# A change to a kernel

A Trainium2 kernel in Tile for eight cores. Each change is traced through the code before it is run; then its result is given, and at the end why.

## The reference

~~~python
import math
import jax, jax.numpy as jnp
from jax import lax
import numpy as np
D_MODEL = 2048
BATCH = 1
SEQ = 512
DEPTH = 1
CHUNK = 64
CONV_WIDTH = D_MODEL
CONV_K = 3
SSM_WIDTH = D_MODEL // 2
SSM_GROUP = 16
SSM_GROUPS = SSM_WIDTH // SSM_GROUP
SSM_STATE = 64
DT_MIN = 0.001
DT_MAX = 0.1
RMS_EPS = 1e-6
_SIZES = (CONV_WIDTH, CONV_WIDTH, CONV_WIDTH, CONV_WIDTH,
          SSM_WIDTH, SSM_WIDTH,
          D_MODEL, D_MODEL)
N_IN = int(sum(_SIZES))
SPLITS = tuple(int(s) for s in np.cumsum(_SIZES)[:-1])
kernel_name = "hybrid_conv_s5_gated_encoder"
def rmsnorm(x, g):
    x32 = x.astype(jnp.float32)
    y = x32 * lax.rsqrt(jnp.mean(x32 * x32, axis=-1, keepdims=True) + RMS_EPS)
    return (y * g.astype(jnp.float32)).astype(x.dtype)
def causal_depthwise_conv(v, w):
    L = v.shape[1]
    vp = jnp.pad(v, ((0, 0), (CONV_K - 1, 0), (0, 0)))
    out = w[0] * vp[:, 0:L]
    for k in range(1, CONV_K):
        out = out + w[k] * vp[:, k:k + L]
    return out
def s5_scan(u, a_re, a_im, log_dt, b_re, b_im, c_re, c_im, d_skip):
    bsz, L, _ = u.shape
    f32 = jnp.float32
    ug = u.astype(f32).reshape(bsz, L, SSM_GROUPS, SSM_GROUP)
    lam = lax.complex(a_re.astype(f32), a_im.astype(f32))
    dt = jnp.exp(log_dt.astype(f32))[:, None]
    lam_bar = jnp.exp(lam * dt)
    b = lax.complex(b_re.astype(f32), b_im.astype(f32))
    b_bar = ((lam_bar - 1.0) / lam)[..., None] * b
    bu = jnp.einsum('gpc,blgc->blgp', b_bar, ug.astype(jnp.complex64))
    a = jnp.broadcast_to(lam_bar, bu.shape)
    def combine(e1, e2):
        a1, h1 = e1
        a2, h2 = e2
        return a1 * a2, a2 * h1 + h2
    _, h = lax.associative_scan(combine, (a, bu), axis=1)
    c = lax.complex(c_re.astype(f32), c_im.astype(f32))
    y = jnp.einsum('gcp,blgp->blgc', c, h).real + d_skip.astype(f32) * ug
    return y.reshape(bsz, L, SSM_WIDTH)
def hybrid_layer(x, norm_g, w_in, conv_w, w_out_a, a_re, a_im, log_dt, b_re, b_im,
                 c_re, c_im, d_skip, w_glu, b_glu, w_out_b, w_o):
    h = rmsnorm(x, norm_g)
    proj = jnp.einsum('bld,dn->bln', h, w_in)
    v, bg, cg, za, u, zb, ga, gb = jnp.split(proj, SPLITS, axis=-1)
    ya = bg * causal_depthwise_conv(cg * v, conv_w)
    ya = jnp.einsum('blc,cd->bld', ya * jax.nn.silu(za), w_out_a)
    yb = jax.nn.gelu(s5_scan(u, a_re, a_im, log_dt, b_re, b_im, c_re, c_im, d_skip))
    yb = yb * jax.nn.sigmoid(jnp.einsum('blc,ce->ble', yb, w_glu.astype(jnp.float32))
                             + b_glu.astype(jnp.float32))
    yb = yb.astype(x.dtype)
    yb = jnp.einsum('blc,cd->bld', yb * jax.nn.silu(zb), w_out_b)
    m = jax.nn.sigmoid(ga) * ya + jax.nn.sigmoid(gb) * yb
    return x + jnp.einsum('bld,de->ble', m, w_o)
def setup_float32(seed: int = 0) -> dict:
    key = jax.random.key(0)
    ks = jax.random.split(key, 20)
    f32 = jnp.float32
    n = lambda k, shape, s: jax.random.normal(k, shape, f32) * s
    res_scale = 1.0 / math.sqrt(2.0 * DEPTH)
    G, P, c = SSM_GROUPS, SSM_STATE, SSM_GROUP
    a_im_base = math.pi * jnp.arange(P, dtype=f32)
    return {
        "x": n(ks[0], (BATCH, SEQ, D_MODEL), 1.0),
        "norm_g": 1.0 + n(ks[1], (DEPTH, D_MODEL), 0.02),
        "w_in": n(ks[2], (DEPTH, D_MODEL, N_IN), D_MODEL ** -0.5),
        "conv_w": n(ks[3], (DEPTH, CONV_K, CONV_WIDTH), CONV_K ** -0.5),
        "w_out_a": n(ks[4], (DEPTH, CONV_WIDTH, D_MODEL), CONV_WIDTH ** -0.5),
        "a_re": -0.5 + n(ks[5], (DEPTH, G, P), 0.01),
        "a_im": a_im_base + n(ks[6], (DEPTH, G, P), 0.01),
        "log_dt": jax.random.uniform(ks[7], (DEPTH, G), f32,
                                     math.log(DT_MIN), math.log(DT_MAX)),
        "b_re": n(ks[8], (DEPTH, G, P, c), (2.0 * c) ** -0.5),
        "b_im": n(ks[9], (DEPTH, G, P, c), (2.0 * c) ** -0.5),
        "c_re": n(ks[10], (DEPTH, G, c, P), (2.0 * P) ** -0.5),
        "c_im": n(ks[11], (DEPTH, G, c, P), (2.0 * P) ** -0.5),
        "d_skip": n(ks[12], (DEPTH, G, c), 1.0),
        "w_glu": n(ks[13], (DEPTH, SSM_WIDTH, SSM_WIDTH), SSM_WIDTH ** -0.5),
        "b_glu": n(ks[14], (DEPTH, SSM_WIDTH), 0.02),
        "w_out_b": n(ks[15], (DEPTH, SSM_WIDTH, D_MODEL), SSM_WIDTH ** -0.5),
        "w_o": n(ks[16], (DEPTH, D_MODEL, D_MODEL), D_MODEL ** -0.5 * res_scale),
        "final_g": 1.0 + n(ks[17], (D_MODEL,), 0.02),
    }
def reference_float32(x, norm_g, w_in, conv_w, w_out_a, a_re, a_im, log_dt, b_re, b_im,
              c_re, c_im, d_skip, w_glu, b_glu, w_out_b, w_o, final_g):
    for i in range(DEPTH):
        x = hybrid_layer(x, norm_g[i], w_in[i], conv_w[i], w_out_a[i], a_re[i], a_im[i],
                         log_dt[i], b_re[i], b_im[i], c_re[i], c_im[i], d_skip[i],
                         w_glu[i], b_glu[i], w_out_b[i], w_o[i])
    return rmsnorm(x, final_g)
_drawn_inputs = setup_float32
def setup_float32(seed=0):
    import zlib
    import numpy as np
    out = dict(_drawn_inputs(seed))
    spreads = {}
    factors = {'norm_g': 5.742,
     'a_re': 64.0,
     'a_im': 64.0,
     'log_dt': 64.0,
     'b_re': 64.0,
     'b_im': 64.0,
     'c_re': 64.0,
     'c_im': 64.0,
     'b_glu': 200.0,
     'final_g': 22.465,
     'd_skip': 4.719,
     'w_glu': 6.535,
     'w_out_b': 4.125}
    for name, (base, spread) in spreads.items():
        noise = np.random.default_rng([zlib.crc32(name.encode()), seed]).standard_normal(out[name].shape)
        drawn = base * np.exp(spread * noise) if base else spread * noise
        out[name] = __import__('jax').numpy.asarray(drawn.astype(out[name].dtype))
    for name, factor in factors.items():
        out[name] = (out[name] * factor).astype(out[name].dtype)
    return out
def setup_inputs():
    return {k: jnp.asarray(v).astype(jnp.bfloat16) for k, v in setup_float32(0).items()}
def reference(**inputs):
    out = reference_float32(**{k: v.astype(jnp.float32) for k, v in inputs.items()})
    return jax.tree.map(lambda v: v.astype(jnp.bfloat16), out)
~~~

## The kernel

This version passes the check below. Parts that the changes do not touch are left out, as marked.

~~~python
import math
import concourse.bass as bass
from concourse import mybir
from concourse.masks import make_identity
from concourse.replica_groups import CoreAddress, get_dma_mask_from_physical, logical_to_physical_core_id
BF = mybir.dt.bfloat16
F32 = mybir.dt.float32
ALU = mybir.AluOpType
ACT = mybir.ActivationFunctionType
PSUM = bass.MemoryType.PSUM
ALL = ("core_a", "core_b", "hbm")
GROUPS = [list(range(8))]
MAGIC = 12582912.0
TWO_PI = 6.2831849
EPS = 1e-6
NL = 6
NP = (16 - NL) // 2
def input_shard_spec():
    return {
        "conv_w": (None, None, ALL),
        "w_out_a": (None, None, ALL),
        "a_re": (None, ALL, None),
        "a_im": (None, ALL, None),
        "log_dt": (None, ALL),
        "b_re": (None, ALL, None, None),
        "b_im": (None, ALL, None, None),
        "c_re": (None, ALL, None, None),
        "c_im": (None, ALL, None, None),
        "d_skip": (None, ALL, None),
# ... lines 30 to 35 stand in the diff
    V, S, P, T = nc.vector, nc.scalar, nc.gpsimd, nc.tensor
# ... lines 37 to 58 stand in the diff
            xv = x.rearrange("(j t) d -> j t d", t=4)
            w_in = ins["w_in"][0].rearrange("(k p) n -> p k n", p=128)
            rows = sb.tile([128, 128], BF, name="rows")
# ... lines 62 to 68 stand in the diff
            wu, wz = wuz[:].rearrange("p (a k) n -> p a (k n)", a=2)[:, 0].rearrange("p (k n) -> p k n", n=128), \
                wuz[:].rearrange("p (a k) n -> p a (k n)", a=2)[:, 1].rearrange("p (k n) -> p k n", n=128)
            V.memset(rows[:], 0.0)
            S.dma_start(out=xl[:, :, 0:256], in_=xv[:, :, 0:256])
            S.dma_start(out=rows[0:16, :], in_=ins["norm_g"][0].rearrange("(k p) -> k p", p=128))
            pid = nc.sync.partition_id()
            nc.sync.dma_start(out=xw, in_=x[bass.ds(pid * 64, 64), :].rearrange("(j t) d -> t j d", t=4))
            def load_x(c):
                return nc.sync.dma_start(out=xl[:, :, c * 256:(c + 1) * 256], in_=xv[:, :, c * 256:(c + 1) * 256])
            def load_a(c):
                ks = slice(c * 4, (c + 1) * 4)
                i1 = nc.sync.dma_start(out=wv[:, ks, :], in_=w_in[:, ks, bass.ds(pid * 256, 256)])
                nc.sync.dma_start(out=wcg[:, ks, :], in_=w_in[:, ks, bass.ds(pid * 256 + 4096, 256)])
                if c == 0:
                    load_x(1)
                    load_x(2)
                nc.sync.dma_start(out=wu[:, ks, :], in_=w_in[:, ks, bass.ds(pid * 128 + 8192, 128)])
                return i1
            load_a(0)
            load_a(1)
            wrm = sb.tile([128, 512], BF, name="yb")
            V.memset(wrm[:], 0.0)
            pw_ = mm.tile([128, 512], F32, name="mt")
            for _ in range(8):
                T.matmul(pw_[:], lhsT=wrm[:, 0:128], rhs=wrm[:], start=True, stop=True)
            idf = sb.tile([128, 128], F32, name="idf")
            make_identity(nc, idf[:])
            idb = sb.tile([128, 128], BF, name="idb")
            V.tensor_copy(out=idb[:], in_=idf[:])
            P.dma_start(out=ldt[32:36, :], in_=ins["log_dt"][0].rearrange("(a b) -> a b", b=2))
            P.dma_start(out=rows[16:20, :], in_=ins["a_re"][0].rearrange("(a b) p -> a (b p)", b=2))
            P.dma_start(out=rows[20:24, :], in_=ins["a_im"][0].rearrange("(a b) p -> a (b p)", b=2))
            P.dma_start(out=rows[24:30, :], in_=ins["conv_w"][0].rearrange("k (i p) -> (k i) p", p=128))
            P.dma_start(out=rows[30:31, :], in_=ins["b_glu"][:, :])
            P.dma_start(out=rows[31:32, :], in_=ins["d_skip"].rearrange("o g c -> o (g c)"))
            Bn = sb.tile([128, 2, 4, 16], BF, name="Bn")
            Cn = sb.tile([128, 2, 2, 64], BF, name="Cn")
            def load_seg(off):
                t = w8.tile([128, 16, 256], BF, name="wseg")
                nc.sync.dma_start(out=t[:], in_=w_in[:, :, bass.ds(pid * 256 + off, 256)])
                return t
            onesf = sb.tile([128, 128], F32, name="onesf")
            V.memset(onesf[:], 1.0)
            mh = sb.tile([128, 4], F32, name="mh")
            V.memset(mh[:], -0.5)
            epsc = sb.tile([128, 1], F32, name="epsc")
            V.memset(epsc[:], EPS)
            hpi = sb.tile([128, 1], F32, name="hpi")
            V.memset(hpi[:], TWO_PI / 4)
            sel = sb.tile([128, 128], F32, name="sel")
            for a in range(4):
                pr = slice(a * 32, (a + 1) * 32)
                V.tensor_copy(out=sel[pr, :].rearrange("p (b c) -> p b c", b=4),
                              in_=idf[pr, pr].unsqueeze(1).to_broadcast([32, 4, 32]))
            selb = sb.tile([128, 128], BF, name="selb")
            P.tensor_copy(out=selb[:], in_=sel[:])
# ... lines 125 to 128 left out
            png = aux.tile([128, 128], BF, name="ax")
            T.transpose(png[:, 0:16], rows[0:16, :], idb[0:16, 0:16])
            ng = sb.tile([128, 16], F32, name="ng")
            V.tensor_copy(out=ng[:], in_=png[:, 0:16])
            def xtr(k):
                pt = aux.tile([128, 512], BF, name="ax")
                for i in range(4):
                    T.transpose(pt[:, i * 128:(i + 1) * 128], xl[:, i, k * 128:(k + 1) * 128], idb[:])
                if k % 3 != 2:
                    V.tensor_scalar(out=xT[:, k, :], in0=pt[:], scalar1=ng[:, k:k + 1], scalar2=None, op0=ALU.mult)
                else:
                    S.activation(xT[:, k, :], pt[:], ACT.Copy, scale=ng[:, k:k + 1])
# ... lines 141 to 146 left out
            def s_ssq():
                for i in range(2):
                    jk = wk.tile([128, 2, 512], F32, name="jk")
                    S.activation(jk[0:64].rearrange("p a b -> p (a b)"), xw[:, i * 1024:(i + 1) * 1024], ACT.Square,
                                 accum_out=ssq[:, i:i + 1])
            def s_rstd():
                V.tensor_tensor(out=rst[:], in0=ssq[:, 0:1], in1=ssq[:, 1:2], op=ALU.add)
                V.tensor_scalar(out=rst[:], in0=rst[:], scalar1=1.0 / 2048.0, scalar2=EPS, op0=ALU.mult, op1=ALU.add)
                P.tensor_tensor(out=rst[:], in0=rst[:], in1=mh[0:64, 0:1], op=ALU.pow)
            dgs = sb.tile([128, 64], F32, name="dgs")
            P.memset(dgs[:], 0.0)
            def s_dg():
                V.tensor_scalar(out=dgs[0:64, :], in0=idf[0:64, 0:64], scalar1=rst[:], scalar2=None, op0=ALU.mult)
            def s_rbo():
                prb = aux.tile([128, 64], F32, name="ax")
                T.matmul(prb[:], lhsT=onesf[:], rhs=dgs[:], start=True, stop=True)
                V.tensor_copy(out=rbo[:], in_=prb[:])
                cc.remote_dma_broadcast_einops(rbG[:], rbo[:], remote_sem=cc.sems[10], repeat="R p f -> S p R f")
                cc.wait_inc(cc.sems[10], 16, acquire=[rbG[:]])
            xtr(0)
            s_ssq()
            pxo = aux.tile([128, 16 - NL, 64], BF, name="ax")
            for k in range(NL, 16):
                T.transpose(pxo[:, k - NL], xw[:, k * 128:(k + 1) * 128], idb[0:64, 0:64])
            xtr(1)
            xo_ = sb.tile([128, 2, NP, 64], BF, name="xo_")
            for i in range(2):
                V.tensor_tensor(out=xo_[:, i], in0=pxo[:, i * NP:(i + 1) * NP],
                                in1=ng[:, NL + i * NP:NL + (i + 1) * NP].unsqueeze(2).to_broadcast([128, NP, 64]), op=ALU.mult)
                cc.remote_dma_broadcast_einops(XG[i].rearrange("p r k n -> p r (k n)"), xo_[:, i].rearrange("p k n -> p (k n)"),
                                               remote_sem=cc.sems[8 + i], repeat="R p f -> S p R f")
            for i in range(2):
                cc.wait_inc(cc.sems[8 + i], 16, acquire=[XG[i]])
            s_rstd()
            s_dg()
            def behind_exchange():
                sent = cc.last_trigger
                first = load_a(2)
                tc.add_manual_dep(first.ins, sent.ins.name,
# ... lines 186 to 188 left out
                nc.sync.dma_start(out=wz[:], in_=w_in[:, :, bass.ds(pid * 128 + 9216, 128)])
                wza = load_seg(6144)
                wglu = sb.tile([128, 8, 128], BF, name="wglu")
                nc.sync.dma_start(out=wglu[:], in_=ins["w_glu"][0].rearrange("(s p) e -> p s e", p=128))
                for r, nm in enumerate(("re", "im")):
                    P.dma_start(out=Cn[:, r, 0, :], in_=ins["c_" + nm][0].rearrange("g c p -> (g c) p"))
                for r, nm in enumerate(("re", "im")):
                    P.dma_start(out=Bn[:, r], in_=ins["b_" + nm][0].rearrange("(a b) p c -> (b p) a c", b=2))
                return wbg, wza, wglu
            jot = sb.tile([128, 128], F32, name="jot")
            P.iota(jot[:], pattern=[[1, 128]], base=0, channel_multiplier=0,
                   allow_small_or_imprecise_dtypes=True)
            Btz = sb.tile([128, 2, 4, 4, 2, 16], BF, name="Btz")
            P.memset(Btz[:], 0.0)
            CLb = sb.tile([128, 2, 4, 5, 2, 16], BF, name="CLb")
            P.memset(CLb[:], 0.0)
            D = sb.tile([128, 4, 4, 32], BF, name="D")
            P.memset(D[:], 0.0)
            SR = sb.tile([128, 4, 129], BF, name="SR")
            SI = sb.tile([128, 4, 129], BF, name="SI")
            P.memset(SR[:, :, 0:1], 0.0)
            P.memset(SI[:, :, 0:1], 0.0)
# ... lines 211 to 231 left out
            def s_params():
                V.tensor_copy(out=rows[32:36, :].rearrange("a (b p) -> a b p", b=2),
                              in_=ldt[32:36, :].unsqueeze(2).to_broadcast([4, 2, 64]))
                ppr = aux.tile([128, 128], BF, name="ax")
                T.transpose(ppr[:], rows[:], idb[:])
# ... lines 237 to 239 left out
            def s_dskip():
                pd = aux.tile([128, 4], F32, name="ax")
                T.matmul(pd[:], lhsT=selb[:], rhs=gm[:], start=True, stop=True)
                V.tensor_tensor(out=dg32[:], in0=sel[:, 0:32].unsqueeze(1).to_broadcast([128, 4, 32]),
                                in1=pd[:].unsqueeze(2).to_broadcast([128, 4, 32]), op=ALU.mult)
            def s_den():
                V.tensor_tensor(out=den[:], in0=are, in1=are, op=ALU.mult)
                V.tensor_tensor(out=tmp4[:], in0=aim, in1=aim, op=ALU.mult)
                V.tensor_tensor(out=den[:], in0=den[:], in1=tmp4[:], op=ALU.add)
                V.reciprocal(out=den[:], in_=den[:])
            def turns(ph, n_):
                V.tensor_scalar(out=n_, in0=ph, scalar1=MAGIC, scalar2=None, op0=ALU.add)
# ... lines 252 to 254 left out
            def s_exp():
                S.activation(dt[:], ldc, ACT.Exp)
            def s_phase():
# ... lines 258 to 263 left out
                V.tensor_scalar(out=nn[:], in0=th[:], scalar1=1.0 / (2.0 * math.pi), scalar2=MAGIC, op0=ALU.mult, op1=ALU.add)
                V.tensor_scalar(out=nn[:], in0=nn[:], scalar1=MAGIC, scalar2=None, op0=ALU.subtract)
                V.scalar_tensor_tensor(out=f1[:], in0=nn[:], scalar=-C1, in1=th[:], op0=ALU.mult, op1=ALU.add)
                V.scalar_tensor_tensor(out=f1[:], in0=nn[:], scalar=-C2, in1=f1[:], op0=ALU.mult, op1=ALU.add)
                V.tensor_scalar(out=f1[:], in0=f1[:], scalar1=1.0 / (2.0 * math.pi), scalar2=None, op0=ALU.mult)
            a5 = sb.tile([128, 4, 5], F32, name="a5")
            def s_pow():
                S.activation(xt[:], xt[:], ACT.Exp)
# ... lines 272 to 274 left out
                V.tensor_scalar(out=nn[:], in0=f1[:], scalar1=4.0, scalar2=MAGIC, op0=ALU.mult, op1=ALU.add)
                V.tensor_scalar(out=nn[:], in0=nn[:], scalar1=MAGIC, scalar2=None, op0=ALU.subtract)
                V.scalar_tensor_tensor(out=f4[:], in0=f1[:], scalar=4.0, in1=nn[:], op0=ALU.mult, op1=ALU.subtract)
            def s_sin5():
                S.activation(sn5[:], ph5[:], ACT.Sin, scale=TWO_PI)
                S.activation(cs5[:], a5[:], ACT.Sin, scale=-TWO_PI, bias=hpi[:])
            phj = wk.tile([128, 4, 128], F32, name="f", bufs=7)
            aj = wk.tile([128, 4, 128], F32, name="f", bufs=7)
            def s_tab1():
                P.tensor_copy(out=D0[:], in_=xt[:, :, 4:5].to_broadcast([128, 4, 128]))
                P.memset(D0[:, :, 0:1], 0.0)
                V.tensor_tensor(out=phj[:], in0=f4[:].unsqueeze(2).to_broadcast([128, 4, 128]),
                                in1=jot[:].unsqueeze(1).to_broadcast([128, 4, 128]), op=ALU.mult)
                V.tensor_scalar(out=aj[:], in0=phj[:], scalar1=MAGIC, scalar2=None, op0=ALU.add)
# ... lines 289 to 292 left out
            def s_sinj():
                S.activation(sinj[:], phj[:], ACT.Sin, scale=TWO_PI)
                S.activation(cosj[:], aj[:], ACT.Sin, scale=-TWO_PI, bias=hpi[:])
                dmy = wk.tile([128, 1], F32, name="dmy")
                S.activation(dmy[:], hpi[:], ACT.Gelu_apprx_tanh)
            def s_ratio():
# ... lines 299 to 304 left out
                V.tensor_tensor(out=fre[:], in0=fre[:], in1=tmp4[:], op=ALU.add)
# ... lines 306 to 310 left out
            def cmul(eng, tag, shape, ar, ai, br, bi, outs_, conj=False):
# ... lines 312 to 318 left out
                if eng is P:
                    t_ = [wk.tile([128, 320], F32, name=f"cm{q}", bufs=1)[:, 0:n] for q in range(2)]
                else:
                    tj = wk.tile([128, 2, 512], F32, name="jk")
                    t_ = [tj[:, q, 0:n] for q in range(2)]
                for q in range(2):
                    tv.append(t_[q].rearrange(pat, **kw))
                eng.tensor_tensor(out=tv[0], in0=ar, in1=br, op=ALU.mult)
                eng.tensor_tensor(out=tv[1], in0=ai, in1=bi, op=ALU.mult)
                for ps, o_re, _ in outs_:
                    eng.tensor_tensor(out=o_re, in0=tv[0][ps], in1=tv[1][ps], op=ALU.add if conj else ALU.subtract)
                eng.tensor_tensor(out=tv[0], in0=ar, in1=bi, op=ALU.mult)
                eng.tensor_tensor(out=tv[1], in0=ai, in1=br, op=ALU.mult)
                for ps, _, o_im in outs_:
                    eng.tensor_tensor(out=o_im, in0=tv[0][ps], in1=tv[1][ps], op=ALU.subtract if conj else ALU.add)
            HALF = [slice(0, 64), slice(64, 128)]
            def s_bb():
                bc16 = lambda ap: ap.unsqueeze(2).to_broadcast([128, 4, 16])
                cmul(V, "a", [128, 4, 16], bc16(fre[:]), bc16(fim[:]), Bn[:, 0], Bn[:, 1],
                     [(slice(0, 128), Bb[:, 0], Bb[:, 1])])
# ... lines 339 to 343 left out
            def s_bt(r):
                pbt = aux.tile([128, 512], BF, name="ax")
                for gp in range(4):
                    T.transpose(pbt[:, gp * 128:(gp + 1) * 128],
                                Btz[:, r, gp].rearrange("p a b c -> p (a b c)"), idb[:])
                if r == 0:
                    S.copy(out=BT[:, r].rearrange("p a b -> p (a b)"), in_=pbt[:])
                else:
                    S.copy(out=BT[:, r].rearrange("p a b -> p (a b)"), in_=pbt[:])
            def s_cn():
                V.tensor_copy(out=Cn[:, :, 1, :], in_=Cn[:, :, 0, :])
            def s_ct():
                pct = aux.tile([128, 2, 128], BF, name="ax")
                for r in range(2):
                    T.transpose(pct[:, r], Cn[:, r].rearrange("p d c -> p (d c)"), idb[:])
# ... lines 359 to 363 left out
            def s_c():
                pw = lambda t: t[:].unsqueeze(3).to_broadcast([128, 4, 5, 16])
                cc_ = lambda r: Cz[:, r].unsqueeze(2).to_broadcast([128, 4, 5, 16])
                cmul(P, "c", [128, 4, 5, 16], pw(cs5), pw(sn5), cc_(0), cc_(1),
                     [(HALF[b], CLb[HALF[b], 0, :, :, b, :], CLb[HALF[b], 1, :, :, b, :]) for b in range(2)], conj=True)
            def s_taps():
                pk = aux.tile([128, 4, 4, 32], F32, name="ax")
                for gp in range(4):
                    for r in range(2):
                        for s_ in range(4):
                            T.matmul(pk[s_ * 32:(s_ + 1) * 32, gp].rearrange("p t c -> p (t c)"),
                                     lhsT=Btz[:, r, gp, 3].rearrange("p b c -> p (b c)"),
                                     rhs=CLb[:, r, gp, 0:4].rearrange("p t b c -> p (t b c)"),
                                     start=r == 0, stop=r == 1, tile_position=(0, s_ * 32))
                return pk
            def s_toep(pk):
                V.tensor_tensor(out=pk[:, :, 0, :], in0=pk[:, :, 0, :], in1=dg32[:], op=ALU.add)
                for s_ in range(4):
                    pr = slice(s_ * 32, (s_ + 1) * 32)
                    if s_ < 2:
                        S.copy(out=D[pr, :, s_:4, :], in_=pk[pr, :, 0:4 - s_, :])
                    else:
                        V.tensor_copy(out=D[pr, :, s_:4, :], in_=pk[pr, :, 0:4 - s_, :])
            def s_rb():
                gv = rbG[:].rearrange("p r (t j) -> p t r j", t=4)
                for t in range(4):
                    pr = slice(t * 32, (t + 1) * 32)
# ... lines 391 to 394 left out
                S.activation(rb2[:], rb[:], ACT.Square)
                S.activation(rbh[:], rb[:], ACT.Copy, scale=0.25)
            steps = {
                4: [s_params],
                5: [s_exp, s_den],
                6: [s_phase],
                7: [s_pow, s_cn],
                8: [s_sin5, s_tab1],
                9: [s_tab2, s_dskip, s_ct],
                10: [s_ratio, s_sinj],
                11: [s_c, s_bb],
                12: [s_b],
                13: [s_rb],
            }
            pu = mm.tile([128, 512], F32, name="mt")
            pv = [mm.tile([128, 512], F32, name="mt") for _ in range(2)]
            pcg = [mm.tile([128, 512], F32, name="mt") for _ in range(2)]
            def xk(k):
                if k < NL:
                    return xT[:, k, :].rearrange("p (t r j) -> p t r j", t=4, r=8)
                i, kk = divmod(k - NL, NP)
                return XG[i][:, :, kk, :].rearrange("p r (t j) -> p t r j", t=4)
            o4 = lambda ap: ap.rearrange("p (t r j) -> p t r j", t=4, r=8)
            def u_tiles(ks):
                for k in ks:
                    for gp in range(4):
                        for t in range(4):
                            T.matmul(pu[t * 32:(t + 1) * 32, gp * 128:(gp + 1) * 128].rearrange("p (r j) -> p r j", r=8), lhsT=wu[:, k, gp * 32:(gp + 1) * 32],
                                     rhs=xk(k)[:, t], start=k == 0 and gp == 0, stop=k == 15 and gp == 3,
                                     tile_position=(0, t * 32), skip_group_check=True)
            for k in range(16):
                if k == 3:
                    s_rbo()
                    wbg, wza, wglu = behind_exchange()
                st, sp = k == 0, k == 15
                for i in range(2):
                    T.matmul(o4(pv[i][:]), lhsT=wv[:, k, i * 128:(i + 1) * 128], rhs=xk(k), start=st, stop=sp)
                for i in range(2):
                    T.matmul(o4(pcg[i][:]), lhsT=wcg[:, k, i * 128:(i + 1) * 128], rhs=xk(k), start=st, stop=sp)
                if k + 2 < NL:
                    xtr(k + 2)
                if k == 7:
                    u_tiles(range(8))
                for f in steps.get(k, ()):
                    f()
            u_tiles(range(8, 16))
            pk = s_taps()
            wga = load_seg(10240)
            wgb = load_seg(12288)
            wob = sb.tile([128, 8, 256], BF, name="wob")
# ... lines 445 to 470 stand in the diff
                    for at, f in mid:
                        if at == k:
                            f()
                    T.matmul(o4(ps[:]), lhsT=w[:, k, i * 128:(i + 1) * 128] if wide else w[:, k, :],
                             rhs=xk(k), start=k == 0, stop=k == 15)
                return ps
            U = sb.tile([128, 4, 128], BF, name="U")
            V.tensor_tensor(out=U[:], in0=pu[:].rearrange("p (a b) -> p a b", a=4),
                            in1=rbU[:].unsqueeze(1).to_broadcast([128, 4, 128]), op=ALU.mult)
            t1 = [wk.tile([128, 512], F32, name="f", bufs=7) for _ in range(2)]
            cvp = [wk.tile([128, 6, 128], BF, name="cvp") for i in range(2)]
            def evac(ps, mul, out=None):
                f = wk.tile([128, 512], F32, name="f", bufs=7) if out is None else out
                S.copy(out=f[:], in_=ps[:])
                if mul is not None:
                    P.tensor_tensor(out=f[:], in0=f[:], in1=mul[:], op=ALU.mult)
                return f
            def t1_(i):
                evac(pv[i], rb2, t1[i])
            def cvp_(i):
                V.tensor_tensor(out=cvp[i][:, 2:6, :].rearrange("p a b -> p (a b)"), in0=pcg[i][:], in1=t1[i][:], op=ALU.mult)
            s_bt(0)
            s_bt(1)
            s_toep(pk)
            t1_(0)
            pE = [aux.tile([128, 512], F32, name="ax") for _ in range(2)]
            def e_in():
                for r in range(2):
                    for gp in range(4):
                        T.matmul(pE[r][:, gp * 128:(gp + 1) * 128], lhsT=BT[:, r, gp, :], rhs=U[:, gp, :], start=True, stop=True)
            t1_(1)
            pbg = [evac(proj(wbg, 0, mid=[(3, e_in)]), rbh)]
            pbg.append(evac(proj(wbg, 1), rbh))
            ca, sa, d0 = fl(cosj), fl(sinj), fl(D0)
            g12 = wk.tile([128, 2, 512], F32, name="jk")
            g1, g2 = g12[:, 0, :], g12[:, 1, :]
            g3_ = wk.tile([128, 512], F32, name="f", bufs=7)
            g3 = g3_[:]
            h12 = wk.tile([128, 2, 512], F32, name="jk")
            h1, h2 = h12[:, 0, :], h12[:, 1, :]
            V.tensor_tensor(out=g1, in0=pE[0][:], in1=ca, op=ALU.mult)
            V.tensor_tensor(out=g3, in0=pE[1][:], in1=sa, op=ALU.mult)
            V.tensor_tensor(out=g1, in0=g1, in1=g3, op=ALU.add)
            V.tensor_tensor_scan(h1, d0, g1, 0.0, op0=ALU.mult, op1=ALU.add)
            V.tensor_tensor(out=g2, in0=pE[1][:], in1=ca, op=ALU.mult)
            V.tensor_tensor(out=g3, in0=pE[0][:], in1=sa, op=ALU.mult)
            V.tensor_tensor(out=g2, in0=g2, in1=g3, op=ALU.subtract)
            V.tensor_tensor_scan(h2, d0, g2, 0.0, op0=ALU.mult, op1=ALU.add)
            v3 = lambda t: t.rearrange("p (a b) -> p a b", a=4)
            V.tensor_tensor(out=g1, in0=h1, in1=ca, op=ALU.mult)
            V.tensor_tensor(out=g2, in0=h2, in1=sa, op=ALU.mult)
            V.tensor_tensor(out=SR[:, :, 1:129], in0=v3(g1), in1=v3(g2), op=ALU.subtract)
            V.tensor_tensor(out=g1, in0=h2, in1=ca, op=ALU.mult)
            V.tensor_tensor(out=g2, in0=h1, in1=sa, op=ALU.mult)
            V.tensor_tensor(out=SI[:, :, 1:129], in0=v3(g1), in1=v3(g2), op=ALU.add)
            pza = [evac(proj(wza, 0), rb)]
            pY = aux.tile([128, 512], F32, name="ax")
            def y_out():
                gr = [slice(gp * 32, (gp + 1) * 32) for gp in range(4)]
                for t in range(4):
                    for gp in range(4):
                        T.matmul(pY[gr[gp], t * 128:(t + 1) * 128], lhsT=D[:, gp, t, :], rhs=U[:, gp, :],
                                 start=t == 0, stop=False, tile_position=(0, gp * 32), skip_group_check=True)
                for r, st_ in enumerate((SR, SI)):
                    for t in range(4):
                        for gp in range(4):
                            T.matmul(pY[gr[gp], t * 128:(t + 1) * 128],
                                     lhsT=CLb[:, r, gp, t + 1].rearrange("p b c -> p (b c)"),
                                     rhs=st_[:, gp, 0:128], start=False, stop=r == 1 and t == 3,
                                     tile_position=(0, gp * 32), skip_group_check=True)
                S.activation(yb[:], pY[:], ACT.Gelu_apprx_tanh)
            yb = wrm
# ... lines 543 to 549 stand in the diff
                else:
                    S.activation(out, in_, ACT.Tanh, scale=0.5, bias=bias)
            cvp_(0)
            cvp_(1)
            cb = pbg
            for i in range(2):
                V.memset(cvp[i][:, 0:2, 0:1], 0.0)
                V.tensor_copy(out=cvp[i][:, 0:2, 1:128], in_=cvp[i][:, 4:6, 0:127])
                tap = lambda b: cvp[i][:, b:b + 4, :].rearrange("p a b -> p (a b)")
                co = wk.tile([128, 512], BF, name="co")
                V.tensor_scalar(out=co[:], in0=tap(0), scalar1=cwc(0, i), scalar2=None, op0=ALU.mult)
                V.scalar_tensor_tensor(out=co[:], in0=tap(1), scalar=cwc(1, i), in1=co[:], op0=ALU.mult, op1=ALU.add)
                V.scalar_tensor_tensor(out=co[:], in0=tap(2), scalar=cwc(2, i), in1=co[:], op0=ALU.mult, op1=ALU.add)
                V.tensor_tensor(out=cb[i][:], in0=pbg[i][:], in1=co[:], op=ALU.mult)
            zt = sb.tile([128, 512], BF, name="zt")
            tanh_half(zt[:], zs[:])
# ... lines 566 to 582 stand in the diff
            def gate(w, i, nm, mid=()):
                ps = proj(w, i, mid=mid)
                gs = wk.tile([128, 512], F32, name="f", bufs=7)
                V.tensor_tensor(out=gs[:], in0=ps[:], in1=rb[:], op=ALU.mult)
                t_ = sb.tile([128, 512], BF, name=f"s{nm}{i}")
                tanh_half(t_[:], gs[:])
                sg[nm, i] = t_
            pza.append(evac(proj(wza, 1), rb))
            ya_tile(0)
            pgl = aux.tile([128, 512], F32, name="ax")
            def glu():
                for s in range(8):
                    T.matmul(pgl[:], lhsT=wglu[:, s, :], rhs=ybAll[:, s, :], start=s == 0, stop=s == 7)
                gt = sb.tile([128, 512], BF, name="gt")
# ... lines 597 to 701 stand in the diff
~~~

## The check

Each version is built for the chip and then run in the instruction-level simulator with its race detector on. The run must end, and the outputs must be finite and agree with the reference within bounds. A version can fail by a data race, a semaphore race, a deadlock, NaN or inf, wrong values, a read of memory that it has not written, or a refusal by the build. The simulator fills memory that was never written with NaN and refuses most reads of bytes that still belong to an earlier tile. Tile gives a tile its slot at its first write; tiles of one tag take their slots in the order in which the code first writes them, while other ready work may be reordered; a deadlock over slots is found when the kernel is built.

## Change 1, to the kernel above

~~~diff
--- before.py
+++ after.py
@@ -30,6 +30,8 @@
         "w_glu": (None, None, ALL),
         "b_glu": (None, ALL),
         "w_out_b": (None, None, ALL),
+        "w_o": (None, None, ALL),
+        "final_g": (ALL,),
     }
 def kernel(tc, ins, outs):
     nc = tc.nc
@@ -37,22 +39,28 @@
     with (
         tc.tile_pool(name="sb", bufs=1) as sb,
         tc.tile_pool(name="wk", bufs=2) as wk,
-        tc.tile_pool(name="w8", bufs=7) as w8,
+        tc.tile_pool(name="w8", bufs=5) as w8,
         tc.tile_pool(name="mm", bufs=5, space=PSUM) as mm,
         tc.tile_pool(name="aux", bufs=3, space=PSUM) as aux,
     ):
         ybAll = sb.tile([128, 8, 512], BF, name="ybAll")
         yb2All = sb.tile([128, 8, 512], BF, name="yb2All")
         yaAll = sb.tile([128, 2, 8, 512], BF, name="yaAll")
-        MA = [sb.tile([128, 8, 64], BF, name=f"MA{h}") for h in range(2)]
-        G = [ybAll, yb2All]
+        MAx = sb.tile([128, 2, 8, 256], BF, name="MAx")
+        MA = [ybAll[:].rearrange("p r n -> p (r n)")[:, t * 2048:(t + 1) * 2048].rearrange("p (r n) -> p r n", r=8) for t in range(2)]
+        MA += [MAx[:, t] for t in range(2)]
+        xT = sb.tile([128, NL, 512], BF, name="xT")
+        Gx = sb.tile([128, 8, 258], BF, name="Gx")
         XGt = sb.tile([128, 2, 8, NP, 64], BF, name="XGt")
         XG = [XGt[:, i] for i in range(2)]
         rbG = sb.tile([128, 8, 64], F32, name="rbG")
-        shared = [XGt[:], rbG[:], ybAll[:], yb2All[:], yaAll[:], MA[0][:], MA[1][:]]
+        xg_ = XGt[:].rearrange("p a r k n -> p (a r k n)")
+        g_ = lambda ap: ap.rearrange("p (r n) -> p r n", r=8)
+        G = [g_(xg_[:, 0:2064]), g_(xg_[:, 2064:4128]), g_(xT[:].rearrange("p k n -> p (k n)")[:, 0:2064]), Gx[:]]
+        shared = [XGt[:], rbG[:], ybAll[:], yb2All[:], yaAll[:], MAx[:], xT[:], Gx[:]]
         E = mybir.EngineType
         with (
-            tc.collective(replica_groups=GROUPS, shared_outs=shared, sems=11) as cc,
+            tc.collective(replica_groups=GROUPS, shared_outs=shared, sems=17) as cc,
             tc.manual_schedule(engines={E.PE, E.Activation, E.DVE, E.Pool, E.SP}),
         ):
             x = ins["x"][0]
@@ -62,7 +70,6 @@
             ldt = sb.tile([36, 2], BF, name="ldt")
             xl = w8.tile([128, 4, 1024], BF, name="wseg")
             xw = w8.tile([128, 2, 2048], BF, name="wseg")[0:64, 0, :]
-            xT = sb.tile([128, NL, 512], BF, name="xT")
             wv = w8.tile([128, 16, 256], BF, name="wseg")
             wcg = w8.tile([128, 16, 256], BF, name="wseg")
             wuz = w8.tile([128, 16, 256], BF, name="wseg")
@@ -445,26 +452,10 @@
             nc.sync.dma_start(out=wob[:], in_=ins["w_out_b"][0].rearrange("(s p) e -> p s e", p=128))
             woa = sb.tile([128, 16, 256], BF, name="woa")
             nc.sync.dma_start(out=woa[:], in_=ins["w_out_a"][0].rearrange("(s p) e -> p s e", p=128))
-            xo = sb.tile([128, 2, 512], BF, name="xo")
-            xown = x[bass.ds(pid * 64, 64), :].rearrange("(h q) d -> q h d", h=2)
-            for ec in range(4):
-                nc.sync.dma_start(out=xo[ec * 32:(ec + 1) * 32], in_=xown[:, :, ec * 512:(ec + 1) * 512])
-            fg = sb.tile([128, 512], BF, name="fg")
-            for ec in range(4):
-                nc.sync.dma_start(out=fg[ec * 32:(ec + 1) * 32, :],
-                                  in_=ins["final_g"][ec * 512:(ec + 1) * 512].partition_broadcast(32))
-            wo = []
-            wov = ins["w_o"][0].rearrange("(k p) e -> p k e", p=128)
-            wo7 = XGt[:].rearrange("p a r k n -> p (a r k n)")[:, 0:4096].rearrange("p (a n) -> p a n", a=2)
-            def load_wo(q, eng=nc.sync):
-                if q < 7:
-                    t = w8.tile([128, 2, 2048], BF, name="wseg")[:]
-                else:
-                    t = wo7
-                eng.dma_start(out=t, in_=wov[:, 2 * q:2 * q + 2, :])
-                wo.append(t)
-            for q in range(2):
-                load_wo(q)
+            xo = sb.tile([128, 4, 256], BF, name="xo")
+            nc.sync.dma_start(out=xo[:], in_=xv[:, :, bass.ds(pid * 256, 256)])
+            fg = sb.tile([128, 256], BF, name="fg")
+            nc.sync.dma_start(out=fg[:], in_=ins["final_g"][:].partition_broadcast(128))
             def proj(w, i, wide=True, mid=()):
                 ps = mm.tile([128, 512], F32, name="mt")
                 for k in range(16):
@@ -543,7 +534,6 @@
             zs = evac(proj(wz, 0, wide=False, mid=[(9, y_out)]), rb)
             cc.remote_dma_broadcast_einops(ybAll[:], yb[:], remote_sem=cc.sems[0], repeat="R p f -> S p R f")
             cc.wait_inc(cc.sems[0], 16, acquire=[ybAll[:]])
-            load_wo(2, P)
             def tanh_half(out, in_, bias=None):
                 if bias is None:
                     S.activation(out, in_, ACT.Tanh, scale=0.5)
@@ -566,17 +556,13 @@
             zq = sb.tile([128, 512], BF, name="zq")
             V.tensor_scalar(out=zs[:], in0=zs[:], scalar1=0.125, scalar2=None, op0=ALU.mult)
             V.scalar_tensor_tensor(out=zq[:], in0=zt[:], scalar=1.0, in1=zs[:], op0=ALU.add, op1=ALU.mult)
-            perm_in = lambda ap: ap.rearrange("p (ts h j) -> p h ts j", h=2, j=8)
-            perm_out = lambda ap: ap.rearrange("p (h ts j) -> p h ts j", h=2, j=8)
             def ya_tile(i):
                 za = pza[i]
                 zt_ = wk.tile([128, 512], BF, name="zt_")
                 tanh_half(zt_[:], za[:])
                 V.tensor_tensor(out=za[:], in0=za[:], in1=cb[i][:], op=ALU.mult)
                 ya = wk.tile([128, 512], BF, name="ya")
-                for h in range(2):
-                    V.scalar_tensor_tensor(out=perm_out(ya[:])[:, h], in0=perm_in(zt_[:])[:, h], scalar=1.0,
-                                           in1=perm_in(za[:])[:, h], op0=ALU.add, op1=ALU.mult)
+                V.scalar_tensor_tensor(out=ya[:], in0=zt_[:], scalar=1.0, in1=za[:], op0=ALU.add, op1=ALU.mult)
                 cc.remote_dma_broadcast_einops(yaAll[:, i], ya[:], remote_sem=cc.sems[2 + i], repeat="R p f -> S p R f")
                 cc.wait_inc(cc.sems[2 + i], 16, acquire=[yaAll[:, i]])
             sg = {}
@@ -597,105 +583,90 @@
                 tanh_half(gt[:], pgl[:], bias=bgl[:])
                 gq = sb.tile([128, 512], BF, name="gq")
                 V.tensor_tensor(out=gq[:], in0=yb[:], in1=zq[:], op=ALU.mult)
-                for h in range(2):
-                    V.scalar_tensor_tensor(out=perm_out(yb2[:])[:, h], in0=perm_in(gt[:])[:, h], scalar=1.0,
-                                           in1=perm_in(gq[:])[:, h], op0=ALU.add, op1=ALU.mult)
+                V.scalar_tensor_tensor(out=yb2[:], in0=gt[:], scalar=1.0, in1=gq[:], op0=ALU.add, op1=ALU.mult)
                 cc.remote_dma_broadcast_einops(yb2All[:], yb2[:], remote_sem=cc.sems[1], repeat="R p f -> S p R f")
                 cc.wait_inc(cc.sems[1], 16, acquire=[yb2All[:]])
                 ya_tile(1)
             yb2 = sb.tile([128, 512], BF, name="yb2")
             gate(wga, 0, "ga", mid=[(10, glu)])
-            load_wo(3, P)
-            load_wo(4, P)
             gate(wga, 1, "ga")
-            load_wo(5)
+            wo = w8.tile([128, 16, 256], BF, name="wseg")
+            nc.sync.dma_start(out=wo[:], in_=ins["w_o"][0].rearrange("(k p) e -> p k e", p=128))
             gate(wgb, 0, "gb")
             gate(wgb, 1, "gb")
             dmy2 = wk.tile([128, 1], F32, name="dmy")
             S.activation(dmy2[:], epsc[:], ACT.Sqrt)
-            for q in range(6, 8):
-                load_wo(q)
-            for h in range(2):
-                hs = slice(h * 256, (h + 1) * 256)
-                m = wk.tile([128, 8, 2, 8, 4], BF, name="m")
+            def mix(t):
+                ts = slice(t * 128, (t + 1) * 128)
+                m = wk.tile([128, 2, 128], BF, name="m")
                 for i in range(2):
                     es = slice(i * 128, (i + 1) * 128)
                     pyb = mm.tile([128, 512], F32, name="mt")
                     for s in range(8):
-                        T.matmul(pyb[:, 0:256], lhsT=wob[:, s, es], rhs=yb2All[:, s, hs], start=s == 0, stop=s == 7)
+                        T.matmul(pyb[:, 0:128], lhsT=wob[:, s, es], rhs=yb2All[:, s, ts], start=s == 0, stop=s == 7)
                     pya = mm.tile([128, 512], F32, name="mt")
                     for ii in range(2):
                         for s in range(8):
-                            T.matmul(pya[:, 0:256], lhsT=woa[:, s * 2 + ii, es], rhs=yaAll[:, ii, s, hs],
+                            T.matmul(pya[:, 0:128], lhsT=woa[:, s * 2 + ii, es], rhs=yaAll[:, ii, s, ts],
                                      start=ii == 0 and s == 0, stop=ii == 1 and s == 7)
-                    v_ = lambda ap: ap.rearrange("p (ts j) -> p ts j", j=8)
-                    mb = wk.tile([128, 256], F32, name="mb")
-                    ma = wk.tile([128, 256], F32, name="ma")
-                    V.scalar_tensor_tensor(out=v_(mb[:]), in0=perm_in(sg["gb", i][:])[:, h], scalar=1.0,
-                                           in1=v_(pyb[:, 0:256]), op0=ALU.add, op1=ALU.mult)
-                    V.scalar_tensor_tensor(out=v_(ma[:]), in0=perm_in(sg["ga", i][:])[:, h], scalar=1.0,
-                                           in1=v_(pya[:, 0:256]), op0=ALU.add, op1=ALU.mult)
-                    q4 = lambda ap: ap.rearrange("p (t s j) -> p t s j", t=4, s=8)
-                    V.tensor_tensor(out=m[:, :, i].rearrange("p s j t -> p t s j"), in0=q4(ma[:]), in1=q4(mb[:]), op=ALU.add)
-                cc.remote_dma_broadcast_einops(MA[h][:], m[:].rearrange("p s i j t -> p s (i j t)"),
-                                               remote_sem=cc.sems[4 + h], rearrange="R p S f -> S p R f")
-                cc.wait_inc(cc.sems[4 + h], 16, acquire=[MA[h][:]])
-            ov = outs[0][0].rearrange("(r h q) (ec e) -> h ec q r e", r=8, h=2, ec=4)
-            def w_o(h, mid=None):
+                    mb = wk.tile([128, 128], F32, name="mb")
+                    ma = wk.tile([128, 128], F32, name="ma")
+                    V.scalar_tensor_tensor(out=mb[:], in0=sg["gb", i][:, ts], scalar=1.0, in1=pyb[:, 0:128],
+                                           op0=ALU.add, op1=ALU.mult)
+                    V.scalar_tensor_tensor(out=ma[:], in0=sg["ga", i][:, ts], scalar=1.0, in1=pya[:, 0:128],
+                                           op0=ALU.add, op1=ALU.mult)
+                    V.tensor_tensor(out=m[:, i], in0=ma[:], in1=mb[:], op=ALU.add)
+                cc.remote_dma_broadcast_einops(MA[t], m[:].rearrange("p i n -> p (i n)"), remote_sem=cc.sems[4 + t],
+                                               repeat="R p f -> S p R f")
+                cc.wait_inc(cc.sems[4 + t], 16, acquire=[MA[t]])
+            for t in range(4):
+                mix(t)
+            ov = outs[0][0].rearrange("(c t) d -> t c d", t=4)
+            ot_ = [w8.tile([128, 2, 2048], BF, name="wseg") for _ in range(2)]
+            GSEM = [11, 12, 13, 14]
+            def w_o(t):
                 po = mm.tile([128, 512], F32, name="mt")
-                if h:
-                    for ec in range(4):
-                        T.matmul(po[ec * 32:(ec + 1) * 32, :], lhsT=idb[:, ec * 32:(ec + 1) * 32], rhs=xo[:, h, :],
-                                 start=True, stop=False)
+                T.matmul(po[:, 0:256], lhsT=idb[:], rhs=xo[:, t, :], start=True, stop=False)
                 for k in range(16):
-                    if mid is not None and k == mid[0]:
-                        mid[1]()
-                    for ec in range(4):
-                        T.matmul(po[ec * 32:(ec + 1) * 32, :], lhsT=MA[h][:, k // 2, (k % 2) * 32:(k % 2) * 32 + 32],
-                                 rhs=wo[k // 2][:, k % 2, ec * 512:(ec + 1) * 512], start=h == 0 and k == 0, stop=k == 15)
+                    T.matmul(po[:, 0:256], lhsT=MA[t][:, k // 2, (k % 2) * 128:(k % 2 + 1) * 128], rhs=wo[:, k, :],
+                             start=False, stop=k == 15)
                 return po
-            class Rows:
-                def __init__(self, h, po):
-                    self.h = h
-                    self.sq = wk.tile([128, 1], F32, name="sq")
-                    self.rg = wk.tile([128, 512], F32, name="f", bufs=7)
-                    jk3 = wk.tile([128, 512], BF, name="jk3")
-                    if h == 0:
-                        V.tensor_tensor(out=self.rg[:], in0=po[:], in1=xo[:, h, :], op=ALU.add)
-                        S.activation(jk3[:], self.rg[:], ACT.Square, accum_out=self.sq[:])
+            def send(t, po):
+                mine = G[t][:, 0, :]
+                jk3 = wk.tile([128, 256], BF, name="jk3")
+                S.activation(jk3[:], po[:, 0:256], ACT.Square, accum_out=mine[:, 256:258].bitcast(F32))
+                V.tensor_tensor(out=mine[:, 0:256], in0=po[:, 0:256], in1=fg[:], op=ALU.mult)
+            def gather(t):
+                sm = wk.tile([128, 1], F32, name="sm")
+                for arm in tc.SwitchCoreId([E.Pool, E.SP, E.DVE, E.Activation]):
+                    rank = arm.logical % 8
+                    at = lambda r: logical_to_physical_core_id(arm.logical - rank + r, arm.node_id_4)
+                    masks = [get_dma_mask_from_physical(at(r), at(0)) for r in range(8)]
+                    if rank:
+                        to = CoreAddress.from_physical(at(0))
+                        cc.remote_dma(G[t][:, rank, :], G[t][:, 0, :], remote_sem=cc.sems[GSEM[t]], pid=to.pnc, routing_id=to.rid,
+                                      dma_engine_mask=masks[rank])
                     else:
-                        S.activation(jk3[:], po[:], ACT.Square, accum_out=self.sq[:])
-                        V.tensor_tensor(out=self.rg[:], in0=po[:], in1=fg[:], op=ALU.mult)
-                def store(self):
-                    h = self.h
-                    pq = aux.tile([128, 1], F32, name="ax")
-                    for ec in range(4):
-                        T.matmul(pq[ec * 32:(ec + 1) * 32, :], lhsT=sel[:, ec * 32:(ec + 1) * 32], rhs=self.sq[:],
-                                 start=True, stop=True, tile_position=(0, ec * 32))
-                    rs = wk.tile([128, 1], F32, name="rs")
-                    S.activation(rs[:], pq[:], ACT.Sqrt, scale=1.0 / 2048.0, bias=epsc[:])
-                    V.reciprocal(out=rs[:], in_=rs[:])
-                    fo = wk.tile([128, 512], BF, name="ya")
-                    if h == 0:
-                        V.scalar_tensor_tensor(out=fo[:], in0=self.rg[:], scalar=rs[:], in1=fg[:], op0=ALU.mult, op1=ALU.mult)
-                    else:
-                        V.tensor_scalar(out=fo[:, 0:336], in0=self.rg[:, 0:336], scalar1=rs[:], scalar2=None, op0=ALU.mult)
-                        S.activation(fo[:, 336:512], self.rg[:, 336:512], ACT.Copy, scale=rs[:])
-                    for arm in tc.SwitchCoreId([E.Pool, E.SP] + [E.Activation] * h):
-                        rank = arm.logical % 8
-                        at = lambda r: logical_to_physical_core_id(arm.logical - rank + r, arm.node_id_4)
-                        masks = [get_dma_mask_from_physical(at(r), at(0)) for r in range(8)]
-                        if rank:
-                            to = CoreAddress.from_physical(at(0))
-                            cc.remote_dma(G[h][:, rank, :], fo[:], remote_sem=cc.sems[6 + h], pid=to.pnc, routing_id=to.rid,
-                                          dma_engine_mask=masks[rank])
-                        else:
-                            for ec in range(4):
-                                (S if h else nc.sync).dma_start(out=ov[h, ec][:, 0, :], in_=fo[ec * 32:(ec + 1) * 32, :])
-                            cc.wait_inc(cc.sems[6 + h], sum(bin(m).count("1") for m in masks[1:]), acquire=[G[h][:]])
-                            for ec in range(4):
-                                nc.sync.dma_start(out=ov[h, ec][:, 1:8, :], in_=G[h][ec * 32:(ec + 1) * 32, 1:8, :])
-            po0 = w_o(0)
-            r0 = Rows(0, po0)
-            po1 = w_o(1, mid=(8, r0.store))
-            Rows(1, po1).store()
+                        cc.wait_inc(cc.sems[GSEM[t]], sum(bin(m).count("1") for m in masks[1:]), acquire=[G[t]])
+                        V.tensor_reduce(out=sm[:], in_=G[t][:, :, 256:258].bitcast(F32).rearrange("p r o -> p (r o)"),
+                                        axis=mybir.AxisListType.X, op=ALU.add)
+                        S.activation(sm[:], sm[:], ACT.Sqrt, scale=1.0 / 2048.0, bias=epsc[:])
+                        V.reciprocal(out=sm[:], in_=sm[:])
+                        o = ot_[t // 2][:, t % 2]
+                        o3 = o.rearrange("p (r n) -> p r n", r=8)
+                        V.tensor_scalar(out=o3[:, 0:4], in0=G[t][:, 0:4, 0:256], scalar1=sm[:], scalar2=None, op0=ALU.mult)
+                        S.activation(o3[:, 4:6], G[t][:, 4:6, 0:256], ACT.Copy, scale=sm[:])
+                        P.tensor_scalar(out=o3[:, 6:8], in0=G[t][:, 6:8, 0:256], scalar1=sm[:], scalar2=None, op0=ALU.mult)
+                        nc.sync.dma_start(out=ov[t], in_=o)
+            po = w_o(0)
+            send(0, po)
+            po = w_o(1)
+            send(1, po)
+            gather(0)
+            po = w_o(2)
+            send(2, po)
+            gather(1)
+            po = w_o(3)
+            send(3, po)
+            gather(2)
+            gather(3)
~~~

### Trace

1. Hunks in order.
- Specs: `w_o` and `final_g` become sharded.
- Pools and buffers: `w8` goes from 7 to 5 bufs. `MA[0..1]` become views of `ybAll`, `MA[2..3]` of the new `MAx`. `xT` moves up into `shared`. `G[0..1]` view `XGt`, `G[2]` views `xT`, `G[3]` is `Gx`. `sems` goes from 11 to 17.
- `xo`, `fg` get new shapes; `load_wo` is gone.
- `perm_in`/`perm_out` are removed from `ya`, `yb2`.
- One `wo` tile of tag `wseg`; `mix(t)` over four column blocks, sems 4 to 7.
- `w_o(t)`, `send`, `gather`, sems 11 to 14, `ot_` in `wseg`, output stores by rank 0.

2. Space. `w8` gives back 2 × 8192 = 16384 bytes per partition and the old `MA` 2048. `MAx` adds 8192 and `Gx` 8 × 258 × 2 = 4128. `fg`, `m`, `ma`, `mb` shrink. The net is a decrease, so no sum is needed.

3. View sizes. `ybAll` holds 8 × 512 = 4096 elements, two views of 2048 = 8 × 256. `XGt` holds 2 × 8 × 5 × 64 = 5120, and `G[1]` ends at 4128. `xT` holds 6 × 512 = 3072 ≥ 2064. A row of 258 bf16 is 516 bytes, and the fp32 sum sits at byte 512. `G[1]` starts at byte 4128. All are multiples of 4, which meets the alignment that the Trainium skill (SBUF page) asks of an operand.

4. Do five `wseg` slots jam? First writes run `xl, xw, wv, wcg, wuz, wbg, wza, wga, wgb, wo, ot_[0], ot_[1]`. `wbg` and `wza` are loaded at k == 3 and need the slots of `xl` and `xw`. `xw` is last read by `s_ssq` and the `pxo` transposes, before the loop. `xl` is last read by `xtr(5)`, issued at k = 3 after `behind_exchange()`. So a load on SP waits for a later PE instruction.
   Does that PE instruction need SP work behind the load? It needs `xl` columns 640 to 768, loaded by `load_x(2)` inside `load_a(0)`, and the k = 3 matmuls need chunk 0. Its evacuation (5 % 3 == 2) runs on S. None needs `wbg`, `wz`, `wza` or `wglu`, so SP resumes afterwards. (Lines 186 to 188 are left out, but `wbg` is a `load_seg` there by its return.)

5. Later slots. `wga` and `wgb` follow the k loop, where `wv` and `wcg` end at k = 15. `wo` comes after `gate(wga, 1)`; `wuz` ended with `proj(wz...)`, `wbg` with `proj(wbg, 1)`, `wza` with `proj(wza, 1)`. The two `ot_` tiles find two of these slots free. No cycle appears.

6. Can a peer overwrite `ybAll` with `MA[0]` while this core still reads it in `glu()`? The sender's `m` needs `pyb`, whose matmuls read all eight `yb2All[:, s, ts]`, after the wait on sem 1. Each peer's `yb2` is computed from `gt`, from `pgl`, from that peer's own reads of `ybAll`. So every reader has finished before any core can send `MA`. The wait `cc.wait_inc(cc.sems[1], 16, ...)` closes it. `MAx` has no other user.

7. Can a peer's row land in core 0's `XGt` or `xT` while core 0 still runs `proj`? Rank r sends `G[t]` after `w_o(t)`, which reads every `MA[t]` row, core 0's included. Core 0 sends `m` only after `mb`, `ma` for i = 0 and 1, which use all four `sg` tiles and matmuls issued behind the last gate. The Trainium skill (TensorE page) states that matmuls complete in program order. The reads of `xk(k)` are thus over, for `G[0]`, `G[1]` and `G[2]` alike. Locally, `mine` is a tracked write.

8. Semaphores. 0; 1; 2, 3; 4 to 7; 8, 9; 10; 11 to 14: every index is below 17 and each is waited on for one exchange. Old uses of 6 and 7 for the gather are gone. In `gather`, rank 0 waits for the sum of popcounts of `masks[1:]`, matching the seven senders, each with its own mask.

9. Cross-core progress. Rank 0's DVE, ACT, Pool and SP stop in `gather(0)` until seven rows arrive. A peer needs `MA[0]` and `MA[1]` to reach its own `gather(0)`; all four `mix` sends precede. PE is outside the switch and continues. `gather(3)` needs only `MA[3]`, sent already. Every engine used in an arm (V, S, P, sync) is listed in `SwitchCoreId`.

10. Indices. Column t·128 + j is token 4j + t (from `xv` and `o4`). `mix(1)` takes 128:256, so t = 1. Row k of `w_o` is core k // 2, half k % 2; for k = 5, core 2, columns 128:256, channel block 5, matching `es` and the shard of 256. `po` is [128 tokens, 256], with `idb` times `xo[:, t, :]` adding `x` at start=True, then k = 0..15 with stop at 15. `xo` from `xv[:, :, pid*256...]` matches, and `ov[t]` of "(c t) d -> t c d" puts row c at token 4c + t. `ya` and `yb2` lose the permutation on both write and read, and `sg` is read as `[:, ts]`.

11. Norm. `accum_out` on S gives the fp32 sum of 256 squares, V writes `po * fg`, and the two write different bytes. Both read one PSUM bank; the tracker serializes the pair. Rank 0 sums eight fp32 words, takes Sqrt with scale 1/2048 and reciprocal, and scales slots 0:4, 4:6, 6:8, all eight. Slot 0 was written locally, slots 1 to 7 by peers, so every byte read has a writer.

12. Legality. `P.tensor_scalar` reads SBUF only, so the PSUM ban does not bite. The reduce output is fp32. `"p r o -> p (r o)"` merges a strided r (129 words) with o of size 1; element order is plain, though whether the helper accepts that merge is builder behaviour not printed. `sm` and `ot_` are first written inside the arm, `ot_` with slots free by step 5.

13. Weighing. The riskiest new access is the broadcast into `MA[0]` over `ybAll`, closed by the sem 1 wait that every sender passes. The `xl` slot wait is closed by `xtr(5)` needing nothing behind it. What remains is the helper's handling of the size-1 merge and of tiles born in an arm. The forecast is that the version passes.

Verdict before the run: it passes the check (chance of passing: 77 in 100).

### Result

The version produced NaN or inf.

~~~text
concourse.bass_interp.WorkerFailure: Worker process crashed during simulation: 3 (exit code 1), 5 (exit code 1)
Worker 3 raised bass_rust.NonfiniteError: XGt_115 has 1 nan elements, 0.0030281007751937986%
(The other workers' errors are in this exception's `raised`, and on stderr.)
~~~

## Trying a fix

Worker 3 reports 1 NaN element in `XGt_115`, at 0.00302810...%: one of 33024 = 128 × 258. That is one row block of `G[0]` or `G[1]`, which `cc.remote_dma(G[t][:, rank, :], G[t][:, 0, :], ...)` sends as bf16. Its last two bf16 slots hold one fp32 sum, written through `mine[:, 256:258].bitcast(F32)`. The low 16 bits of a finite sum are arbitrary. Read as bf16, 254 of the 65536 patterns are NaN, so about 0.5 is expected over 128 partitions. The data are thus likely finite and the dtype of the send wrong. A repair must move the same bytes under a dtype in which they are finite. Casting both operands to F32 mends all four `t`, keeps the sum exact and stays one DMA. `rank 0` already reads the sums as F32.

~~~diff
--- before.py
+++ after.py
@@ -645,5 +645,5 @@
                     if rank:
                         to = CoreAddress.from_physical(at(0))
-                        cc.remote_dma(G[t][:, rank, :], G[t][:, 0, :], remote_sem=cc.sems[GSEM[t]], pid=to.pnc, routing_id=to.rid,
+                        cc.remote_dma(G[t][:, rank, :].bitcast(F32), G[t][:, 0, :].bitcast(F32), remote_sem=cc.sems[GSEM[t]], pid=to.pnc, routing_id=to.rid,
                                       dma_engine_mask=masks[rank])
                     else:
~~~

Each row becomes 129 fp32 words. A word made of two bf16 values takes its exponent from the upper one, so finite products stay finite, and the last word is the sum itself. Rows start at multiples of 516 bytes and `G[1]` at 4128, all multiples of 4. Bytes, masks and counts do not change. The risks are that the remote call refuses a bitcast view of a shared buffer, and a later fault that the stop hid. Chance of passing: 82 in 100.

The patched version passed the check.

The run confirms that the dtype view of the send alone stopped the check; the patched version was not run on a chip. The same 516 bytes per partition move, so the patch only quiets the check and gives up nothing. No other printed remote copy covers a packed sum. "A repair must move the same bytes" is too strong: a sum rounded to bf16, for example, is other bytes and also a finite value, at a loss of precision.

## Why change 1 failed

A remote copy's operand is checked for NaN under the dtype of its view, not under the dtype in which its bytes were written. That rule follows from the message and from the run in which only that view was changed. Before the change the same copy sent `fo`, a BF tile whose every element was a computed bf16 value, and the fp32 sum `self.sq` stayed in a tile of its own and was never sent.

On a chip the copy has equal dtypes and no cast, so it moves the bytes unchanged, and only the checker objects.

The trace in hindsight. No step visited the dtype of the remote copy. Step 11 saw that "`accum_out` on S gives the fp32 sum" and concluded that every byte read has a writer. Step 3 checked the word's place for alignment only. It was assumed that finite data stays finite under every view. Splitting the fp32 word into two bf16 patterns would have shown otherwise.

Step 9 is right that rank 0's four engines stop, but it gives no mechanism. `cc.wait_inc` itself executes nothing; each engine is held by its own instructions that depend on the wait: `V.tensor_reduce` by `acquire=[G[t]]`, ACT and Pool through `sm` and `G[t]`, SP through `o`. The conclusion of progress stands.

Step 13 is false where it says that only the size-1 merge and the tiles born in an arm remain open: the view of the send was open too, and the forecast failed on it.

Step 13 left open the `"p r o -> p (r o)"` merge and the tiles first written in an arm; the patched version keeps both, so neither stops the build or the run.

To carry over. When a change packs an fp32 value into a bf16 tile by bitcast, check the dtype view of every later access that covers those bytes, copies included, because this simulator refuses a remote copy whose operand holds NaN under the view's dtype.
